# A change to a kernel

A Trainium2 kernel in raw Bass. Each change is traced through the code before it is run; then its result is given, and at the end why.

## The inputs

From the reference program:

~~~python
D_MODEL = 1024
BATCH = 1
SEQ = 256
DEPTH = 1
N_META = 16
EPS = 1e-5
SSD_HEAD_DIM = 64
SSD_WIDTH = D_MODEL
SSD_HEADS = SSD_WIDTH // SSD_HEAD_DIM
SSD_GROUPS = 2
SSD_STATE = 128
SSD_CONV = 4
SSD_CHUNK = 128
GLA_HEADS = 4
GLA_K_WIDTH = D_MODEL // 2
GLA_V_WIDTH = D_MODEL
GLA_KEY_DIM = GLA_K_WIDTH // GLA_HEADS
GLA_VAL_DIM = GLA_V_WIDTH // GLA_HEADS
GLA_RANK = 16
GLA_TAU = 16.0
GLA_CHUNK = 16
MIX_WIDTH = SSD_WIDTH + GLA_V_WIDTH
XBC_WIDTH = SSD_WIDTH + 2 * SSD_GROUPS * SSD_STATE
IN_WIDTH = SSD_WIDTH + XBC_WIDTH + SSD_HEADS + 2 * GLA_K_WIDTH + 2 * GLA_V_WIDTH + GLA_RANK
N_EXPERTS = 32
TOP_K = 4
D_FF = D_MODEL
SWIGLU_LIMIT = 7.0
SWIGLU_ALPHA = 1.702
MOE_BLOCK = 256
kernel_name = "hymba_ssd_gla_moe_block"
_drawn_inputs = setup_inputs
def setup_inputs(seed: int = 0) -> dict:
    key = jax.random.key(seed)
    ks = jax.random.split(key, 24)
    f32 = jnp.float32
    nrm = lambda k, shape, scale: jax.random.normal(k, shape, f32) * scale
    dt = jnp.exp(jax.random.uniform(ks[6], (DEPTH, SSD_HEADS), f32)
                 * (math.log(0.1) - math.log(1e-3)) + math.log(1e-3))
    return {
        'x': nrm(ks[0], (BATCH, SEQ, D_MODEL), 1.0),
        'meta_tokens': nrm(ks[1], (N_META, D_MODEL), 1.0),
        'mix_norm_w': 1.0 + nrm(ks[2], (DEPTH, D_MODEL), 0.02),
        'w_in': nrm(ks[3], (DEPTH, D_MODEL, IN_WIDTH), D_MODEL ** -0.5),
        'conv_w': nrm(ks[4], (DEPTH, SSD_CONV, XBC_WIDTH), SSD_CONV ** -0.5),
        'conv_b': nrm(ks[5], (DEPTH, XBC_WIDTH), 0.01),
        'dt_bias': dt + jnp.log(-jnp.expm1(-dt)),
        'a_log': jnp.log(jax.random.uniform(ks[7], (DEPTH, SSD_HEADS), f32, 1.0, 16.0)),
        'd_skip': 1.0 + nrm(ks[8], (DEPTH, SSD_HEADS), 0.1),
        'ssd_norm_w': 1.0 + nrm(ks[9], (DEPTH, SSD_WIDTH), 0.02),
        'w_decay_up': nrm(ks[10], (DEPTH, GLA_RANK, GLA_K_WIDTH), GLA_RANK ** -0.5),
        'b_decay': nrm(ks[11], (DEPTH, GLA_K_WIDTH), 0.01),
        'gla_norm_w': 1.0 + nrm(ks[12], (DEPTH, GLA_VAL_DIM), 0.02),
        'w_out': nrm(ks[13], (DEPTH, MIX_WIDTH, D_MODEL), MIX_WIDTH ** -0.5),
        'ffn_norm_w': 1.0 + nrm(ks[14], (DEPTH, D_MODEL), 0.02),
        'w_router': nrm(ks[15], (DEPTH, D_MODEL, N_EXPERTS), D_MODEL ** -0.5),
        'b_router': nrm(ks[16], (DEPTH, N_EXPERTS), 0.01),
        'w_gate_up': nrm(ks[17], (DEPTH, N_EXPERTS, D_MODEL, 2 * D_FF), D_MODEL ** -0.5),
        'b_gate_up': nrm(ks[18], (DEPTH, N_EXPERTS, 2 * D_FF), 0.01),
        'w_down': nrm(ks[19], (DEPTH, N_EXPERTS, D_FF, D_MODEL), D_FF ** -0.5),
        'b_down': nrm(ks[20], (DEPTH, N_EXPERTS, D_MODEL), 0.01),
        'final_norm_w': 1.0 + nrm(ks[21], (D_MODEL,), 0.02),
    }
def setup_inputs(seed=0):
    import zlib
    import numpy as np
    out = dict(_drawn_inputs(seed))
    spreads = {}
    factors = {'conv_b': 2.823,
     'b_decay': 5.173,
     'gla_norm_w': 2.747,
     'b_gate_up': 8.0,
     'b_down': 8.0,
     'final_norm_w': 7.57,
     'b_router': 2.935}
    for name, (base, spread) in spreads.items():
        noise = np.random.default_rng([zlib.crc32(name.encode()), seed]).standard_normal(out[name].shape)
        drawn = base * np.exp(spread * noise) if base else spread * noise
        out[name] = jnp.asarray(drawn.astype(out[name].dtype))
    for name, factor in factors.items():
        out[name] = (out[name] * factor).astype(out[name].dtype)
    return out
~~~

## The kernel

This version passes the check below. Parts that the changes do not touch are left out, as marked.

~~~python
from contextlib import ExitStack
import concourse.bass as bass
from concourse import mybir
F32 = mybir.dt.float32
F32R = mybir.dt.float32r
BF16 = mybir.dt.bfloat16
I32 = mybir.dt.int32
U32 = mybir.dt.uint32
ALU = mybir.AluOpType
ACT = mybir.ActivationFunctionType
AX_X = mybir.AxisListType.X
P = 128
D = 1024
KC = D // P
META = 16
SEQ = 256
T = META + SEQ
EPS = 1e-5
HEADS = 16
HD = 64
# ... lines 21 to 28 left out
GH = 4
# ... lines 30 to 32 left out
NE = 32
# ... lines 34 to 44 left out
PACK = 416
# ... lines 46 to 59 left out
def hybrid_moe_kernel(nc, x, meta, mix_w, w_in, conv_w, conv_b, dt_bias, a_log, d_skip, ssd_w, w_up,
                      b_decay, gla_w, w_out, ffn_w, w_router, b_router, w_gu, b_gu, w_dn, b_dn, fin_w, out):
    with ExitStack() as ctx:
        def sb(name, shape, dt=F32):
            return ctx.enter_context(nc.sbuf_tensor(name, shape, dt))
        def sem(name):
            return ctx.enter_context(nc.semaphore(name))
# ... lines 67 to 76 left out
        ident = sb("ident", [P, P])
        ones = sb("ones", [P, P])
        minmask = sb("minmask", [P, PACK])
# ... lines 80 to 85 left out
        ssx = sb("ssx", [P, 8])
        one_col = sb("one_col", [P, 2 * GH - 1])
        one_row = sb("one_row", [GH, GH, P])
# ... lines 89 to 108 left out
        junk = reg_r[:, 0:D]
        headrow = reg_r[0:HEADS, D:3 * D].rearrange("p (h n) -> p h n", h=HEADS)
# ... lines 111 to 113 left out
        spread = reg_m[0:HEADS, 4 * T + 512:4 * T + 512 + D]
        dtT = reg_q[0:HEADS, 0:384]
        alr = reg_q[0:RANK, 384:384 + T]
        x_rows = reg_x[:, 0:2 * D].rearrange("p (t n) -> p t n", t=2)
        meta_rows = reg_x[0:META, 2 * D:3 * D]
# ... lines 119 to 137 left out
        xn = reg_c[:, 0:2 * D].rearrange("p (t n) -> p t n", t=2)
# ... lines 139 to 145 left out
        finw = reg_m[:, 0:D]
# ... lines 147 to 155 left out
        before = tmp[:, 1, 0:P]
# ... lines 157 to 170 left out
        rank = router_tile(NE + 1)
        rt = router_tile(NE)
        gatesT = reg_m[0:NE, D:D + SEQ]
        most = sb("most", [P, 1], I32)
        bk = [ctx.enter_context(nc.psum_tensor(f"bank{i}", [P, 512], F32)) for i in range(8)]
        x_in = sem("x_in")
        par_in = sem("par_in")
        small_in = sem("small_in")
        wsm_in = sem("wsm_in")
        ffnw_in = sem("ffnw_in")
        x_again = sem("x_again")
# ... lines 182 to 187 left out
        consts = sem("consts")
# ... lines 189 to 192 left out
        ssx_a = sem("ssx_a")
        ssx_v = sem("ssx_v")
        x_norm = sem("x_norm")
# ... lines 196 to 213 left out
        cols_v = sem("cols_v")
# ... lines 215 to 277 left out
        gt_a = sem("gt_a")
        at_t = sem("at_t")
# ... lines 280 to 285 stand in the diff
        fin_a = sem("fin_a")
        stored = sem("stored")
        def panel_halves(n):
# ... lines 289 to 292 left out
                return w[:, 0:4, :], w[:, 4:8, :]
            w = slot[:, (m % 4) * D:(m % 4 + 1) * D]
# ... lines 295 to 300 stand in the diff
            if i >= MRING:
# ... lines 302 to 309 left out
        def sweeps(eng, one_sweep, most_ready):
# ... lines 311 to 313 left out
            with eng.If(count > SLOTS):
# ... lines 315 to 325 stand in the diff
            sp.dma_start(small_cols[:, :, 0:HEADS],
                         w_in[0, :, DT0:Q0].rearrange("(k p) n -> p k n", p=P)).then_inc(wsm_in, 16)
            sp.dma_start(small_cols[:, :, HEADS:],
                         w_in[0, :, ALR0:ALR0 + RANK].rearrange("(k p) n -> p k n", p=P)).then_inc(wsm_in, 16)
            sp.wait_ge(par_in, 6 * 16)
            sp.wait_ge(small_in, 4 * 16)
            for f in range(MIX_FILLS):
                if f == NP + 1:
                    sp.wait_ge(y_v, 8)
                    sp.dma_start(ffnw, ffn_w.broadcast_to([P, D])).then_inc(ffnw_in, 16)
                    sp.wait_ge(kx_t, NCH - 1)
                    sp.dma_start(x_rows, x[0].rearrange("(t p) n -> p t n", p=P)).then_inc(x_again, 16)
                if f == NP + 3:
                    sp.dma_start(bdn, b_dn[0]).then_inc(late_in, 16)
                    sp.wait_ge(vt_t, 6)
                    sp.wait_ge(zeroed, 1)
                    sp.dma_start(bgu[0:NE, :], b_gu[0]).then_inc(late_in, 16)
                if f >= MRING:
                    sp.wait_ge(pj_full, FIRST + 4 * (f - MRING + 1))
                if f < NP:
                    c = PANELS[f]
                    sp.dma_start(ring[:, f % MRING, :].rearrange("p (k n) -> p k n", k=KC),
                                 w_in[0, :, c:c + 512].rearrange("(k p) n -> p k n", p=P)).then_inc(filled[f % MRING], 16)
                else:
                    r = (f - NP) * 512
                    sp.dma_start(ring[:, f % MRING, :].rearrange("p (k n) -> p k n", k=4),
                                 w_out[0, r:r + 512, :].rearrange("(k p) n -> p k n", p=P)).then_inc(filled[f % MRING], 16)
            sp.wait_ge(z_v, 16)
            sp.dma_start(wr, w_router[0].rearrange("(k p) n -> p k n", p=P)).then_inc(router_in, 16)
            sp.dma_start(br, b_router.broadcast_to([P, NE])).then_inc(router_in, 16)
            def sweep(p):
                with sp.Fori(0, NE) as e:
                    for i in range(RING):
                        slot, full, _ = chunk_slot(i)
                        sp.wait_ge(used, e * RING + (p * NE * RING + i + 1))
                        if i >= MRING and isinstance(p, int):
                            sp.wait_ge(wo_t, 16)
# ... lines 363 to 365 left out
                        else:
                            src = w_dn[0, bass.ds(e, 1), (i - 4) * 512:(i - 3) * 512, :].rearrange("o (k p) n -> p (o k) n", p=P)
                            dst = slot.rearrange("p (k n) -> p k n", k=4)
                        sp.dma_start(dst, src).then_inc(full, 16)
            sweeps(sp, sweep, MOST)
            sp.wait_ge(fin_v, 4)
            sp.dma_start(out[0].rearrange("(t p) n -> p t n", p=P), xn).then_inc(stored, 16)
            sp.wait_ge(stored, 16)
        @block.gpsimd
        def _(pool):
            g = nc.gpsimd
            g.memset(ident[:, :], 0.0).then_inc(consts, 1)
            g.memset(ones[:, :], 1.0).then_inc(consts, 1)
            g.memset(par_rows[:, :], 0.0).then_inc(consts, 1)
            pool.wait_ge(consts, 3)
            g.affine_select(out=ident[:, :], in_=ident[:, :], compare_op=ALU.not_equal, fill=1.0, base=0,
                            pattern=[[-1, P]], channel_multiplier=1).then_inc(consts, 1)
            g.memset(minmask[:, :], 0.0).then_inc(consts, 1)
            g.memset(one_col[:, :], 0.0).then_inc(consts, 1)
            g.memset(resets, 1.0).then_inc(consts, 1)
            pool.wait_ge(consts, 7)
            g.memset(one_col[:, GH - 1:GH], 1.0).then_inc(consts, 1)
            for t, base in enumerate((META, 0, 0)):
                cols, _ = tile_queries(t)
                g.affine_select(out=minmask[:, cols], in_=minmask[:, cols], compare_op=ALU.is_ge, fill=-CAUSAL, base=base,
                                pattern=[[1, TILES[t][1]]], channel_multiplier=-1).then_inc(consts, 1)
            g.affine_select(out=resets.rearrange("p (c n) -> p c n", n=CH), in_=resets.rearrange("p (c n) -> p c n", n=CH),
                            compare_op=ALU.is_gt, fill=0.0, base=0, pattern=[[0, GH * NCH], [1, CH]],
                            channel_multiplier=0).then_inc(consts, 1)
            g.iota(slot_no[:, :, :], [[0, 2], [1, SLOTS]], base=0, channel_multiplier=0,
                   allow_small_or_imprecise_dtypes=True).then_inc(consts, 1)
            g.iota(expert_no[:, :], [[1, NE]], base=0, channel_multiplier=0,
                   allow_small_or_imprecise_dtypes=True).then_inc(consts, 1)
# ... lines 399 to 406 left out
            for n in range(FIRST, NPJ + 16):
                low_half(n)
                c = n - ZZ - 2
                if 0 <= c < 8:
# ... lines 411 to 413 left out
                    g.tensor_tensor(sq[:, c % 2, :], mixed[:, c, :], mixed[:, c, :], ALU.mult).then_inc(sq_g, 1)
# ... lines 415 to 427 left out
            g.dma_start(finw, fin_w.unsqueeze(0).broadcast_to([P, D])).then_inc(finw_in, 16)
        @block.tensor
        def _(pe):
            mm = nc.tensor.matmul
            tr = nc.tensor.transpose
            pe.wait_ge(consts, 4)
            pe.wait_ge(par_in, 6 * 16)
            tr(bk[7][:, 0:P], par_rows[:, :], ident[:, :]).then_inc(par_t, 1)
            for n in range(6):
                t = n // 2
                pe.wait_ge(x_norm, t + 1)
                if n >= 2:
# ... lines 440 to 449 stand in the diff
                pe.wait_ge({"R": raw_v, "V": pj_v, "A": pj_a}[owner], freed(n - 2, owner))
            def split_mm(o, w_parts, u_parts, first, final, marks=()):
                (w0, w1), (u0, u1) = w_parts, u_parts
                for ins, mark in zip((mm(o, w0, u0, start=first, stop=False), mm(o, w0, u1, start=False, stop=False)), marks):
                    ins.then_inc(mark, 1)
                return mm(o, w1, u0, start=False, stop=final)
# ... lines 456 to 464 left out
            pe.wait_ge(cols_v, 1)
            pe.wait_ge(small_in, 64)
            for c in range(8):
                last = mm(bk[7][:, P + c:P + c + 1], spread[:, c * P:(c + 1) * P], small[0:HEADS, 3:4], start=True, stop=True)
            last.then_inc(par_t, 1)
            def decay_up():
                pe.wait_ge(pj_a, 1)
                pe.wait_ge(small_in, 64)
                for h in range(GH):
                    mm(bk[2 + h][:, 0:T], wup[:, h * P:(h + 1) * P], alr, start=True, stop=True).then_inc(dec_t, 1)
            def key_columns():
                pe.wait_ge(cols_v, 3)
# ... lines 477 to 480 left out
            def c_times_b():
                pe.wait_ge(silu_a, 4)
                pe.wait_ge(dec_v, GH)
# ... lines 484 to 501 left out
            def head_step(s):
                if s < HEADS:
                    if s >= 2:
                        pe.wait_ge(seg_v, 3 * (s - 1))
                    else:
                        pe.wait_ge(dec_v, GH)
                        pe.wait_ge(cols_v, 4)
                    mm(bk[2 + s % 2][:, 0:SEQ], headrow[:, s, :], acsT[:, META:T], start=True, stop=True).then_inc(bc_t, 1)
# ... lines 510 to 565 left out
            def sum_squares(c):
                pe.wait_ge(sq_g, c + 1)
                if c == 0:
                    pe.wait_ge(xs_v, 6)
                    pe.wait_ge(consts, ALL_CONSTS)
# ... lines 571 to 578 left out
            def spread_rstd(which):
                pe.wait_ge(o_a, 8)
                for i in which:
# ... lines 582 to 584 left out
                    mm(bk[b][:, half * SEQ:(half + 1) * SEQ], one_row[:, row, :], rstd[:, kind, :],
                       start=True, stop=True).then_inc(rstd_t, 1)
            for n in range(FIRST, NPJ):
                m = n - FIRST
                bank_free(n)
                t0 = 0 if n < QQ or KK <= n < ZZ else META
# ... lines 591 to 603 left out
                    last.then_inc((half_t, pj_full)[half], 1)
                if n == 12:
# ... lines 606 to 612 stand in the diff
                        xs_rows(g)
                for s in HEAD_STEPS.get(n, ()):
# ... lines 615 to 628 left out
            for k in range(16):
# ... lines 630 to 633 left out
                for i, (half, t) in enumerate(order):
# ... lines 635 to 640 left out
                        last.then_inc(half_t if k < 15 else tile_t, 1)
                    if i == 2 and k in (3, 7, 11):
# ... lines 643 to 648 stand in the diff
                for j in range(4):
                    c = (4 * half + j) * P
                    last = tr(bk[i][:, j * P:(j + 1) * P], xn[:, t, c:c + P], ident[:, :])
                last.then_inc(xt_t, 1)
            pe.wait_ge(router_in, 32)
            for t, sem_x in enumerate((xt_a, xt_v)):
                pe.wait_ge(sem_x, 2)
                for k in range(KC):
                    last = mm(bk[0][:, t * NE:(t + 1) * NE], xnT[:, k, t * P:(t + 1) * P], wr[:, k, :],
# ... lines 658 to 661 left out
            mm(bk[1][:, 0:NE], before[:, :], chosen[:, 0, :], start=True, stop=True)
            mm(bk[1][:, NE:2 * NE], ones[:, :], chosen[:, 0, :], start=True, stop=False)
            mm(bk[1][:, NE:2 * NE], before[:, :], chosen[:, 1, :], start=False, stop=True)
            mm(bk[2][:, 0:NE], ones[:, :], chosen[:, 0, :], start=True, stop=False)
            mm(bk[2][:, 0:NE], ones[:, :], chosen[:, 1, :], start=False, stop=True).then_inc(rank_t, 1)
# ... lines 667 to 688 left out
            def sweep(p):
# ... lines 690 to 695 left out
                with pe.Fori(0, NE) as e:
# ... lines 697 to 723 left out
                    for j in range(4):
                        last = tr(bk[3][:, j * P:(j + 1) * P], actS[:, j * P:(j + 1) * P], ident[:, :])
# ... lines 726 to 728 left out
                    for i in range(4, 6):
# ... lines 730 to 732 left out
                        for j in range(4):
                            for half in range(2):
                                last = mm(bk[2][half * SLOTS:(half + 1) * SLOTS, :], actT[:, j, i - 4, :],
# ... lines 736 to 739 left out
                    for t in range(2):
                        for half in range(2):
                            r = half * SLOTS
                            last = mm(bk[4 + 2 * t + half][:, :], gT[r:r + SLOTS, t * P:(t + 1) * P], yS[r:r + SLOTS, :],
# ... lines 744 to 749 stand in the diff
        def _(act):
            a = nc.scalar
            def copy(out, in_):
                return a.activation(out, in_, ACT.Copy)
            warmed = [0]
            def table_for(function):
                warmed[0] += 1
                a.activation(small[0:1, 8 + warmed[0]:9 + warmed[0]], ones[0:1, 0:1], function)
            act.wait_ge(consts, 3)
# ... lines 759 to 766 left out
                r += n
            act.dma_start(small[0:HEADS, 0:1], dt_bias.rearrange("a h -> h a")).then_inc(small_in, 16)
# ... lines 769 to 788 stand in the diff
                    copy(wsm_parts[:, 0, :], wsm).then_inc(wsm_a, 1)
            def high_halves(n):
# ... lines 791 to 838 left out
            for n in range(QQ, NPJ):
# ... lines 840 to 864 left out
                for i in OT_STEPS.get(n, ()):
# ... lines 866 to 868 left out
                    a.activation(sq_gla[:, i % 2, :], bk[2 + i % 2][:, 0:SEQ], ACT.Square).then_inc(sqg_a, 1)
                    copy(mixed[:, 8 + i, :], bk[2 + i % 2][:, 0:SEQ]).then_inc(o_a, 1)
                if n == GG + 3:
                    for i in range(2):
                        act.wait_ge(ms_v, i + 1)
                        a.activation(rstd[:, i, :], rstd[:, i, :], ACT.Sqrt).then_inc(ms_a, 1)
# ... lines 875 to 881 left out
            spare = reg_r[:, 2 * D:3 * D]
            table_for(ACT.Sqrt)
# ... lines 884 to 890 stand in the diff
                copy(xnT[:, 4 * i:4 * i + 4, 0:P], bk[i][:, :].rearrange("p (k n) -> p k n", k=4)).then_inc(xt_a, 1)
            for t in range(2):
                act.wait_ge(xn_v, t + 1)
                copy(parts[:, 0, t, :], xn[:, t, :]).then_inc(part_a, 1)
            table_for(ACT.Exp)
# ... lines 896 to 899 left out
            for t in range(2):
                a.activation(ge[:, t, :], m8[:, t, 0:TOPK], ACT.Exp, bias=ssx[:, 4 + t:5 + t]).then_inc(top_a, 1)
            table_for(ACT.Sigmoid)
            def sweep(p):
                act.wait_ge(gath_t, p * (NE + 1) + 1)
                copy(xg, bk[3][:, :].rearrange("p (k s) -> p k s", k=KC)).then_inc(xg_a, 1)
                with act.Fori(0, NE) as e:
# ... lines 907 to 911 left out
                    copy(xg, bk[3][:, :].rearrange("p (k s) -> p k s", k=KC)).then_inc(xg_a, 1)
                    act.wait_ge(yd_t, e + (p * NE + 1))
                    copy(yS, bk[2][:, :]).then_inc(ys_a, 1)
            sweeps(act, sweep, MOST)
            act.wait_ge(fin_v, 1)
            for t in range(2):
                a.activation(spare, x_rows[:, t, :], ACT.Square, accum_out=ssx[:, t:t + 1]).then_inc(fin_a, 1)
                act.wait_ge(fin_a, 1 + t)
            act.wait_ge(fin_v, 2)
            a.activation(ssx[:, 2:4], ssx[:, 2:4], ACT.Sqrt).then_inc(fin_a, 1)
        @block.vector
        def _(dve):
            v = nc.vector
            links = [0]
            def link(ins):
                links[0] += 1
                ins.then_inc(v_link, 1)
                dve.wait_ge(v_link, links[0])
            v.memset(ssx[:, :], 1.0)
            v.memset(dtT, 0.0)
            v.memset(acsT[:, :], 0.0)
            link(v.memset(reg_v[:, KC * T:], 0.0))
            link(v.memset(wsm[:, KC * 32:], 0.0))
# ... lines 935 to 954 stand in the diff
            def low_half(n):
                m, b = n - FIRST, n % SPLITS
                dve.wait_ge(wh_a, 2 * m + 1)
                if m >= SPLITS:
                    dve.wait_ge(half_t, m - SPLITS + 1)
# ... lines 960 to 967 stand in the diff
                if n >= 1:
# ... lines 969 to 971 left out
                    v.tensor_tensor(wsm_parts[:, 1, :], wsm, wsm_parts[:, 0, :].bitcast(F32), ALU.subtract).then_inc(wsm_v, 1)
# ... lines 973 to 978 stand in the diff
            dve.wait_ge(pj_v, 1)
            v.scalar_tensor_tensor(dta[:, 1, :], dta[:, 0, :], -1.0, dta[:, 0, :], ALU.mult, ALU.max).then_inc(sp_v, 1)
            dve.wait_ge(par_t, 2)
            link(v.tensor_copy(par[:, 82:90], bk[7][:, P:P + 8]))
            def conv(n):
                c = conv_chunk(n)
                bank, o = bk[n % 2], xbc[:, c, :]
                dve.wait_ge(tap_a, n - B_C + 1)
                for back in (1, 2, 3):
                    tap = 8 + 12 * (3 - back) + c
                    ins = v.scalar_tensor_tensor(o[:, back:], bank[:, 0:T - back], par[:, tap:tap + 1], o[:, back:],
                                                 ALU.mult, ALU.add)
                    if back < 3:
                        link(ins)
                    else:
                        ins.then_inc(pj_v, 1)
                low_half(n + 2)
            for n in (8, 9):
                conv(n)
            dve.wait_ge(sp_a, 2)
            v.tensor_scalar(dta[:, 2, :], dta[:, 1, :], 1.0, None, ALU.add).then_inc(sp_v, 1)
# ... lines 1000 to 1005 left out
            v.scalar_tensor_tensor(dtT[:, 0:T], dta[:, 0, :], 0.0, dta[:, 3, :], ALU.max, ALU.add).then_inc(cols_v, 1)
            conv(11)
            dve.wait_ge(cols_v, 2)
            link(v.tensor_scalar(dta[:, 0, :], dtT[:, 0:T], small[0:HEADS, 2:3], -1.0, ALU.mult, ALU.mult))
            link(v.memset(dta[:, 1, :], 1.0))
            v.tensor_tensor_scan(acsT[:, 0:T], dta[:, 1, :], dta[:, 0, :], 0.0, ALU.mult, ALU.add).then_inc(cols_v, 1)
            conv(12)
            for h in range(GH):
                dve.wait_ge(dec_t, h + 1)
                v.tensor_scalar(ga[:, h * T:(h + 1) * T], bk[2 + h][:, 0:T], par[:, 76 + h:77 + h], None, ALU.add).then_inc(dec_v, 1)
            dve.wait_ge(dec_v, 4)
            v.scalar_tensor_tensor(gb, ga, -1.0, ga, ALU.mult, ALU.max).then_inc(dec_v, 1)
            conv(13)
            conv(14)
            dve.wait_ge(dec_a, 2)
            dve.wait_ge(consts, ALL_CONSTS)
            v.scalar_tensor_tensor(gc, ga, 0.0, gb, ALU.min, ALU.subtract).then_inc(dec_v, 1)
            dve.wait_ge(dec_v, 6)
            v.tensor_tensor_scan(ga, resets, gc, 0.0, ALU.mult, ALU.add).then_inc(dec_v, 1)
            dve.wait_ge(cols_t, 1)
            v.tensor_copy(keycols[:, :, :].rearrange("p a h -> p (a h)"), bk[6][:, 0:6 * HEADS]).then_inc(cols_v, 1)
            conv(15)
            conv(16)
# ... lines 1029 to 1031 left out
            v.tensor_copy(ends, g_chunks[:, :, CH - 1]).then_inc(dec_v, 1)
            dve.wait_ge(dec_v, 8)
# ... lines 1034 to 1043 stand in the diff
                v.tensor_tensor(dtx[:, t, half * 512:(half + 1) * 512].rearrange("p (h n) -> p h n", h=8),
                                bk[4 + g % 2][:, :].rearrange("p (h n) -> p h n", h=8),
                                keycols[:, 3 + t, 8 * half:8 * half + 8].unsqueeze(2).broadcast_to([P, 8, HD]),
                                ALU.mult).then_inc(xs_v, 1)
            def head_step(s):
                if s < HEADS:
                    dve.wait_ge(bc_t, s + 1)
                    if s == 0:
                        dve.wait_ge(cols_v, 4)
                    if s >= 2:
                        dve.wait_ge(m_v, s - 1)
                    for t in range(3):
                        cols, q = tile_queries(t)
                        v.scalar_tensor_tensor(seg[:, s % 2, cols], bk[2 + s % 2][:, q], keycols[:, t, s:s + 1],
                                               minmask[:, cols], ALU.subtract, ALU.min).then_inc(seg_v, 1)
                if 1 <= s <= HEADS:
# ... lines 1060 to 1063 left out
                    v.tensor_tensor(hm[:, h % 2, :], seg[:, h % 2, :], cb[:, h // 8, :], ALU.mult).then_inc(m_v, 1)
                if s >= 2 and s % 2:
                    c = (s - 3) // 2
                    dve.wait_ge(y_t, 2 * c + 2)
                    v.scalar_tensor_tensor(mixed[:, c, :], xbc[:, c, META:], par[:, 82 + c:83 + c],
                                           bk[6 + c % 2][:, 0:SEQ], ALU.mult, ALU.add).then_inc(y_v, 1)
# ... lines 1070 to 1088 left out
            def mix(c):
# ... lines 1090 to 1093 left out
                if c < 8:
                    v.scalar_tensor_tensor(mixed[:, c, :], mixed[:, c, :], par[:, 68 + c:69 + c], r,
                                           ALU.mult, ALU.mult).then_inc(mix_v, 1)
                else:
                    v.tensor_tensor(mixed[:, c, :], mixed[:, c, :], r, ALU.mult).then_inc(mix_v, 1)
            def gate_ssd(c):
                dve.wait_ge(pj_a, freed(ZZ + c, "A"))
                v.tensor_tensor(mixed[:, c, :], mixed[:, c, :], tmp[:, c % 2, :], ALU.mult).then_inc(z_v, 1)
            for n in range(QQ, NPJ):
                if n not in GLA_STEPS:
                    low_half(n + 2)
                if QQ <= n < KK:
# ... lines 1106 to 1108 left out
                    v.scalar_tensor_tensor(qd[:, h, :], bk[n % 2][:, 0:SEQ], float(P) ** -0.5, gb[:, h * T + META:(h + 1) * T],
                                           ALU.mult, ALU.mult).then_inc(pj_v, 1)
                if KK <= n < VV:
# ... lines 1112 to 1114 left out
                    v.tensor_tensor(ga[:, h * T:(h + 1) * T], bk[n % 2][:, 0:T], ga[:, h * T:(h + 1) * T], ALU.mult).then_inc(pj_v, 1)
# ... lines 1116 to 1120 left out
                if n == ZZ:
                    dve.wait_ge(y_t, HEADS)
# ... lines 1123 to 1138 left out
                if n == GG + 4:
                    for i in range(2):
                        dve.wait_ge(ms_a, i + 1)
                        v.reciprocal(rstd[:, i, :], rstd[:, i, :]).then_inc(rec_v, 1)
                if n >= GG:
# ... lines 1144 to 1146 left out
                    v.scalar_tensor_tensor(mixed[:, 8 + c, :], mixed[:, 8 + c, :], par[:, 80 + c % 2:81 + c % 2],
                                           tmp[:, n % 2, :], ALU.mult, ALU.mult).then_inc(z_v, 1)
                if n == GG + 3:
                    dve.wait_ge(ss_t, 8)
                    dve.wait_ge(ssg_t, 8)
                    for i, (b, width) in enumerate(((4, 512), (6, 256))):
                        v.tensor_scalar(rstd[:, i, :], bk[b][0:GH, 0:SEQ], 1.0 / width, EPS,
                                        ALU.mult, ALU.add).then_inc(ms_v, 1)
# ... lines 1155 to 1166 left out
            link(v.memset(gates[:, :, :], 0.0))
            dve.wait_ge(x_again, 16)
            for t, (done, count) in enumerate(((tile_t, 1), (wo_t, 16))):
                dve.wait_ge(done, count)
                for half in range(2):
                    o = x_rows[:, t, half * 512:(half + 1) * 512]
                    v.tensor_tensor(o, bk[4 + 2 * t + half][:, :], o, ALU.add).then_inc(h_v, 1)
# ... lines 1174 to 1182 stand in the diff
                dve.wait_ge(xt_t, 3 + i)
                v.tensor_copy(xnT[:, 4 * i:4 * i + 4, P:2 * P],
                              bk[2 + i][:, :].rearrange("p (k n) -> p k n", k=4)).then_inc(xt_v, 1)
            dve.wait_ge(xn_v, 2)
            for t in range(2):
                dve.wait_ge(part_a, t + 1)
                v.tensor_tensor(resid[:, t, :], xn[:, t, :], parts[:, 0, t, :], ALU.subtract).then_inc(part_v, 1)
            dve.wait_ge(lg_t, 1)
            dve.wait_ge(router_in, 32)
            link(v.tensor_tensor(lg, bk[0][:, 0:2 * NE].rearrange("p (t n) -> p t n", t=2),
                                 br.unsqueeze(1).broadcast_to([P, 2, NE]), ALU.add))
# ... lines 1194 to 1196 left out
            v.tensor_scalar(ssx[:, 4:6], m8[:, :, 0], -1.0, None, ALU.mult).then_inc(top_v, 1)
            v.max_index(i8[:, 0, :], m8[:, 0, :], lg[:, 0, :])
            link(v.max_index(i8[:, 1, :], m8[:, 1, :], lg[:, 1, :]))
            link(v.tensor_copy(i8f, i8[:, :, 0:TOPK]))
            link(v.tensor_tensor(is_choice, expert_no[:, :].unsqueeze(1).broadcast_to([P, 2 * TOPK, NE]),
                                 i8f.rearrange("p t c -> p (t c)").unsqueeze(2).broadcast_to([P, 2 * TOPK, NE]), ALU.is_equal))
            v.tensor_reduce(chosen, is_choice.rearrange("p (t c) n -> p t n c", t=2), AX_X, ALU.add).then_inc(sel_v, 1)
# ... lines 1204 to 1209 left out
            v.tensor_scalar(rank[:, :, 0:NE], rt, -1.0, None, ALU.add).then_inc(rank_v, 1)
            def gates_and_most():
# ... lines 1212 to 1217 left out
                v.tensor_reduce(gates[:, :, 0:NE], gate_of.rearrange("p (t c) n -> p t n c", t=2), AX_X, ALU.add).then_inc(gates_v, 1)
                v.tensor_reduce(ssx[:, 6:7], bk[2][:, 0:NE], AX_X, ALU.max).then_inc(table_v, 1)
                dve.wait_ge(table_v, 1)
                v.tensor_copy(most[:, :], ssx[:, 6:7]).then_inc(table_v, 1)
# ... lines 1222 to 1227 left out
            def sweep(p):
                if isinstance(p, int):
                    dve.wait_ge(rank_v, 1)
                else:
                    v.tensor_scalar(rank[:, :, :], rank[:, :, :], -float(SLOTS), None, ALU.add).then_inc(shift_v, 1)
# ... lines 1233 to 1238 left out
                with dve.Fori(0, NE) as e:
                    dve.wait_ge(gu_t, e + (p * NE + 1))
                    v.tensor_copy(esel, ident[:, bass.ds(e, 1)].broadcast_to([P, SLOTS])).then_inc(esel_v, 1)
                    dve.wait_ge(pg_t, e + (p * NE + 1))
                    for t in range(2):
                        last = v.tensor_scalar(pg[:, t, :], slot_no[:, :, :].rearrange("p a s -> p (a s)"),
                                               rank[:, t, bass.ds(e, 1)], gates[:, t, bass.ds(e, 1)], ALU.is_equal, ALU.mult)
# ... lines 1246 to 1252 left out
                    v.scalar_tensor_tensor(upS, upS, 1.0, gateS, ALU.add, ALU.mult).then_inc(clip_v, 1)
                    dve.wait_ge(clip_v, e * 3 + (p * NE * 3 + 3))
                    dve.wait_ge(sig_a, e + (p * NE + 1))
                    v.tensor_tensor(actS, upS, sigS, ALU.mult).then_inc(act_v, 1)
                    dve.wait_ge(at_t, e + (p * NE + 1))
                    v.tensor_copy(actT.rearrange("p j h s -> p (j h s)"), bk[3][:, :]).then_inc(at_v, 1)
                dve.wait_ge(comb_t, p * NE + NE)
            sweeps(dve, sweep, MOST)
            for t in range(2):
                for half in range(2):
                    o = x_rows[:, t, half * 512:(half + 1) * 512]
                    last = v.tensor_tensor(o, bk[4 + 2 * t + half][:, :], o, ALU.add)
            last.then_inc(fin_v, 1)
            dve.wait_ge(fin_a, 2)
            v.tensor_scalar(ssx[:, 2:4], ssx[:, 0:2], 1.0 / D, EPS, ALU.mult, ALU.add).then_inc(fin_v, 1)
            dve.wait_ge(fin_a, 3)
            link(v.reciprocal(ssx[:, 2:4], ssx[:, 2:4]))
            dve.wait_ge(finw_in, 16)
            for t in range(2):
                v.scalar_tensor_tensor(xn[:, t, :], x_rows[:, t, :], ssx[:, 2 + t:3 + t], finw, ALU.mult, ALU.mult).then_inc(fin_v, 1)
_INS = ['x', 'meta_tokens', 'mix_norm_w', 'w_in', 'conv_w', 'conv_b', 'dt_bias', 'a_log', 'd_skip', 'ssd_norm_w',
        'w_decay_up', 'b_decay', 'gla_norm_w', 'w_out', 'ffn_norm_w', 'w_router', 'b_router', 'w_gate_up',
        'b_gate_up', 'w_down', 'b_down', 'final_norm_w']
_OUTS = [((1, SEQ, D), 'float32')]
# ... lines 1277 to 1294 left out
~~~

## The check

Each version is built for the chip and then run in the instruction-level simulator with its race detector on. The run must end, and the outputs must be finite and agree with the reference within bounds. A version can fail by a data race, a semaphore race, a deadlock, NaN or inf, wrong values, a read of memory that it has not written, or a refusal by the build. The simulator fills memory that was never written with NaN and refuses most reads of bytes that still belong to an earlier tile.

## Change 1, to the kernel above

~~~diff
--- before.py
+++ after.py
@@ -280,6 +280,7 @@
         at_v = sem("at_v")
         yd_t = sem("yd_t")
         ys_a = sem("ys_a")
+        comb0_t = sem("comb0_t")
         comb_t = sem("comb_t")
         shift_v = sem("shift_v")
         fin_v = sem("fin_v")
@@ -295,6 +296,8 @@
             return w[:, 0:512].rearrange("p (k c) -> p k c", k=4), w[:, 512:D].rearrange("p (k c) -> p k c", k=4)
         def halves(t, b):
             return (t[:, b, 0:512].rearrange("p (k c) -> p k c", k=4), t[:, b, 512:D].rearrange("p (k c) -> p k c", k=4))
+        def token_group(t):
+            return (META + t * P, P) if t < 2 else (0, META)
         def conv_chunk(n):
             return n - B_C + 8 if n < XS else n - XS
         def chunk_slot(i):
@@ -315,11 +318,13 @@
                 with eng.Fori(1, SWEEPS) as p:
                     one_sweep(p)
         ALL_CONSTS = 14
+        BRIDGE = 9
         MOST = 3
         block = ctx.enter_context(nc.Block())
         @block.sync
         def _(sp):
-            sp.dma_start(x_rows, x[0].rearrange("(t p) n -> p t n", p=P)).then_inc(x_in, 16)
+            for t in range(2):
+                sp.dma_start(x_rows[:, t, :], x[0, t * P:(t + 1) * P, :]).then_inc(x_in, 16)
             sp.dma_start(meta_rows, meta).then_inc(x_in, 16)
             sp.wait_ge(cleared, 1)
             small_cols = wsm[:, 0:KC * 32].rearrange("p (k n) -> p k n", k=KC)
@@ -440,10 +445,10 @@
                     pe.wait_ge(raw_v, n - 1)
                 for j in range(4):
                     c = (4 * (n % 2) + j) * P
-                    if t == 0:
+                    if t == 2:
                         last = tr(bk[n % 2][:, j * P:j * P + META], meta_rows[:, c:c + P], ident[0:META, 0:META])
                     else:
-                        last = tr(bk[n % 2][:, j * P:(j + 1) * P], x_rows[:, t - 1, c:c + P], ident[:, :])
+                        last = tr(bk[n % 2][:, j * P:(j + 1) * P], x_rows[:, t, c:c + P], ident[:, :])
                 last.then_inc(pj_full, 1)
             def bank_free(n):
                 owner = OWNER[n - 2]
@@ -606,7 +611,7 @@
                     decay_up()
                 if n == 14:
                     key_columns()
-                if n == 18:
+                if n == 19:
                     c_times_b()
                 if n in (20, 21):
                     for g in range(3 * (n - 20), 3 * (n - 19)):
@@ -643,6 +648,8 @@
                         last.then_inc(used, 1)
                     if i == 3:
                         last.then_inc(wo_t, 1)
+            for i in range(BRIDGE):
+                mm(bk[0][:, 0:PACK], ident[:, :], minmask[:, :], start=True, stop=True)
             for i in range(4):
                 t, half = i // 2, i % 2
                 pe.wait_ge(xn_v, t + 1)
@@ -744,6 +751,8 @@
                                       start=False, stop=False, skip_group_check=True)
                             if t == half == 0:
                                 last.then_inc(used, 1)
+                            if (t, half) == (0, 1):
+                                last.then_inc(comb0_t, 1)
                     last.then_inc(comb_t, 1)
             sweeps(pe, sweep, MOST)
         @block.scalar
@@ -769,20 +778,30 @@
             act.dma_start(small[0:HEADS, 1:2], a_log.rearrange("a h -> h a")).then_inc(small_in, 16)
             act.dma_start(small[0:HEADS, 3:4], d_skip.rearrange("a h -> h a")).then_inc(small_in, 16)
             act.dma_start(wup, w_up[0]).then_inc(small_in, 16)
-            act.wait_ge(x_in, 32)
+            table_for(ACT.Sqrt)
             act.wait_ge(cleared, 1)
-            a.activation(junk[0:META, :], meta_rows, ACT.Square, accum_out=ssx[0:META, 0:1]).then_inc(ssx_a, 1)
-            for t in range(2):
-                act.wait_ge(ssx_a, t + 1)
-                a.activation(junk, x_rows[:, t, :], ACT.Square, accum_out=ssx[:, 1 + t:2 + t]).then_inc(ssx_a, 1)
-            act.wait_ge(ssx_v, 1)
-            a.activation(ssx[:, 3:6], ssx[:, 3:6], ACT.Sqrt).then_inc(ssx_a, 1)
+            def row_squares(i):
+                act.wait_ge(x_in, 16 * (i + 1))
+                if i < 2:
+                    a.activation(junk, x_rows[:, i, :], ACT.Square, accum_out=ssx[:, i:i + 1]).then_inc(ssx_a, 1)
+                else:
+                    a.activation(junk[0:META, :], meta_rows, ACT.Square, accum_out=ssx[0:META, 2:3]).then_inc(ssx_a, 1)
+            def row_root(i):
+                act.wait_ge(ssx_v, i + 1)
+                a.activation(ssx[:, 3 + i:4 + i], ssx[:, 3 + i:4 + i], ACT.Sqrt).then_inc(ssx_a, 1)
+            row_squares(0)
+            act.wait_ge(ssx_a, 1)
+            row_squares(1)
+            row_root(0)
+            act.wait_ge(ssx_a, 2)
+            row_squares(2)
+            row_root(1)
+            row_root(2)
             act.wait_ge(small_in, 64)
             a.activation(small[0:HEADS, 2:3], small[0:HEADS, 1:2], ACT.Exp).then_inc(sp_a, 1)
             for n in range(6):
                 act.wait_ge(raw_v, n + 1)
-                w = META if n < 2 else P
-                c = 0 if n < 2 else META + (n // 2 - 1) * P
+                c, w = token_group(n // 2)
                 copy(uh[:, 4 * (n % 2):4 * (n % 2) + 4, c:c + w], u_raw[:, 4 * (n % 2):4 * (n % 2) + 4, c:c + w]).then_inc(high_a, 1)
                 if n == 1:
                     act.wait_ge(wsm_in, 32)
@@ -884,7 +903,7 @@
             for t in range(2):
                 act.wait_ge(h_v, 2 * t + 2)
                 a.activation(spare, x_rows[:, t, :], ACT.Square, accum_out=ssx[:, t:t + 1]).then_inc(ssx_a, 1)
-                act.wait_ge(ssx_v, 2 + t)
+                act.wait_ge(ssx_v, 4 + t)
                 a.activation(ssx[:, 2 + t:3 + t], ssx[:, 2 + t:3 + t], ACT.Sqrt).then_inc(ssx_a, 1)
             for i in range(2):
                 act.wait_ge(xt_t, i + 1)
@@ -935,20 +954,22 @@
             v.memset(dta[:, 1, :], 1.0).then_inc(cleared, 1)
             dve.wait_ge(par_t, 1)
             link(v.tensor_copy(par[:, :], bk[7][:, 0:P]))
-            dve.wait_ge(ssx_a, 3)
-            v.tensor_scalar(ssx[:, 3:6], ssx[:, 0:3], 1.0 / D, EPS, ALU.mult, ALU.add).then_inc(ssx_v, 1)
-            dve.wait_ge(ssx_a, 4)
-            link(v.reciprocal(ssx[:, 3:6], ssx[:, 3:6]))
-            v.tensor_scalar(meta_rows, meta_rows, ssx[0:META, 3:4], None, ALU.mult).then_inc(x_norm, 1)
-            for t in range(2):
-                v.tensor_scalar(x_rows[:, t, :], x_rows[:, t, :], ssx[:, 4 + t:5 + t], None, ALU.mult).then_inc(x_norm, 1)
-            dve.wait_ge(consts, 4)
-            v.tensor_copy(spread.rearrange("p (h n) -> p h n", h=HEADS),
-                          ident[0:HEADS, 0:HEADS].unsqueeze(2).broadcast_to([HEADS, HEADS, HD]))
-            v.tensor_copy(one_row[:, :, :], ident[0:GH, 0:GH].unsqueeze(2).broadcast_to([GH, GH, P]))
-            v.tensor_copy(headrow[:, :, :], ident[0:HEADS, 0:HEADS].unsqueeze(2).broadcast_to([HEADS, HEADS, P])).then_inc(cols_v, 1)
+            def row_mean(i):
+                dve.wait_ge(ssx_a, (1, 2, 4)[i])
+                v.tensor_scalar(ssx[:, 3 + i:4 + i], ssx[:, i:i + 1], 1.0 / D, EPS, ALU.mult, ALU.add).then_inc(ssx_v, 1)
+            def row_scale(i):
+                dve.wait_ge(ssx_a, (3, 5, 6)[i])
+                link(v.reciprocal(ssx[:, 3 + i:4 + i], ssx[:, 3 + i:4 + i]))
+                rows, n = (x_rows[:, i, :], P) if i < 2 else (meta_rows, META)
+                v.tensor_scalar(rows, rows, ssx[0:n, 3 + i:4 + i], None, ALU.mult).then_inc(x_norm, 1)
+            row_mean(0)
+            row_mean(1)
+            row_scale(0)
+            row_mean(2)
+            row_scale(1)
+            row_scale(2)
             def low_u(n):
-                k0, c, w = 4 * (n % 2), 0 if n < 2 else META + (n // 2 - 1) * P, META if n < 2 else P
+                k0, (c, w) = 4 * (n % 2), token_group(n // 2)
                 dve.wait_ge(high_a, n + 1)
                 v.tensor_tensor(ul[:, k0:k0 + 4, c:c + w], u_raw[:, k0:k0 + 4, c:c + w],
                                 uh[:, k0:k0 + 4, c:c + w].bitcast(F32), ALU.subtract).then_inc(low_v, 1)
@@ -960,8 +981,7 @@
                 v.tensor_tensor(halves(wl, b)[0], panel_halves(n)[0], halves(wh, b)[0].bitcast(F32), ALU.subtract).then_inc(wl_v, 1)
             for n in range(6):
                 t, k0 = n // 2, 4 * (n % 2)
-                w = META if t == 0 else P
-                c = 0 if t == 0 else META + (t - 1) * P
+                c, w = token_group(t)
                 dve.wait_ge(pj_full, n + 1)
                 v.tensor_tensor(u_raw[:, k0:k0 + 4, c:c + w], bk[n % 2][:, :].rearrange("p (k n) -> p k n", k=4)[:, :, 0:w],
                                 par[:, k0:k0 + 4].unsqueeze(2).broadcast_to([P, 4, w]), ALU.mult).then_inc(raw_v, 1)
@@ -973,6 +993,11 @@
             low_u(5)
             low_half(FIRST)
             low_half(FIRST + 1)
+            dve.wait_ge(consts, 4)
+            v.tensor_copy(spread.rearrange("p (h n) -> p h n", h=HEADS),
+                          ident[0:HEADS, 0:HEADS].unsqueeze(2).broadcast_to([HEADS, HEADS, HD]))
+            v.tensor_copy(one_row[:, :, :], ident[0:GH, 0:GH].unsqueeze(2).broadcast_to([GH, GH, P]))
+            v.tensor_copy(headrow[:, :, :], ident[0:HEADS, 0:HEADS].unsqueeze(2).broadcast_to([HEADS, HEADS, P])).then_inc(cols_v, 1)
             dve.wait_ge(pj_full, 7)
             dve.wait_ge(small_in, 64)
             v.tensor_scalar(dta[:, 0, :], bk[0][0:HEADS, 0:T], small[0:HEADS, 0:1], None, ALU.add).then_inc(pj_v, 1)
@@ -1034,10 +1059,10 @@
             v.tensor_tensor(g_chunks, ends.unsqueeze(2).broadcast_to([P, GH * NCH, CH]), g_chunks, ALU.subtract).then_inc(dec_v, 1)
             for n in (17, 18):
                 conv(n)
+            conv(19)
             for g in range(2):
                 dve.wait_ge(cb_t, g + 1)
                 v.tensor_copy(cb[:, g, :], bk[4 + g][:, 0:PACK]).then_inc(cb_v, 1)
-            conv(19)
             def xs_rows(g):
                 t, half = g // 2, g % 2
                 dve.wait_ge(xs_t, g + 1)
@@ -1174,9 +1199,9 @@
             dve.wait_ge(ffnw_in, 16)
             for t in range(2):
                 r = ssx[:, 2 + t:3 + t]
-                dve.wait_ge(ssx_a, 5 + 2 * t)
+                dve.wait_ge(ssx_a, 7 + 2 * t)
                 v.tensor_scalar(r, ssx[:, t:t + 1], 1.0 / D, EPS, ALU.mult, ALU.add).then_inc(ssx_v, 1)
-                dve.wait_ge(ssx_a, 6 + 2 * t)
+                dve.wait_ge(ssx_a, 8 + 2 * t)
                 link(v.reciprocal(r, r))
                 v.scalar_tensor_tensor(xn[:, t, :], x_rows[:, t, :], r, ffnw, ALU.mult, ALU.mult).then_inc(xn_v, 1)
             for i in range(2):
~~~

### Trace

1. The hunks, in order.
- New semaphore `comb0_t`.
- New helper `token_group(t)`: t=0 → (16,128), t=1 → (144,128), t=2 → (0,16).
- `BRIDGE = 9`. The x load is split into two DMAs, so three DMAs (x tile 0, x tile 1, meta) each add 16 to `x_in`.
- PE transposes: meta becomes group t=2 and x tiles become t=0,1, in `bk[n % 2]`.
- `c_times_b` moves from n=18 to n=19 (banks 4 and 5).
- Nine bridge matmuls go into `bk[0][:, 0:PACK]` from `ident` and `minmask`.
- `comb0_t` is incremented at (t, half) = (0, 1).
- ACT: early `table_for(ACT.Sqrt)`; `act.wait_ge(x_in, 32)` is removed; `row_squares`/`row_root` use `ssx` columns 0..5.
- ACT high copies use `token_group`; the later `ssx_v` wait goes from 2+t to 4+t.
- DVE: `row_mean`/`row_scale`; `low_u` and the `u_raw` loop use `token_group`; the `spread`, `one_row` and `headrow` copies move after `low_half(FIRST + 1)`; `conv(19)` goes before the `cb` copies; later `ssx_a` waits become 7+2t and 8+2t.

2. `x_in` before the change. Two DMAs fed it, x and meta, for a total of 32, and ACT waited for 32. Only the full total satisfies that wait, so it proved both transfers landed.

3. `x_in` after. SP issues three DMAs back to back: `for t in range(2): sp.dma_start(x_rows[:, t, :], ...).then_inc(x_in, 16)` and then `sp.dma_start(meta_rows, meta).then_inc(x_in, 16)`. No SP wait stands between them, so all three can be in flight. ACT runs `act.wait_ge(x_in, 16 * (i + 1))`, that is 16, 32 and 48.

Does 16 prove that x tile 0 landed? Each x DMA has 128 partitions, so it uses 16 engines and each engine posts +1. The meta DMA has 16 rows and also spreads over 16. The Trainium skill's page on DMA bandwidth and descriptors states that with two DMAs in flight on one semaphore, a wait for 16·(k+1) can pass before DMA k has fully landed, because the later DMA's early engine completions fill the count. Example: engines 0 to 14 finish tile 0 (15), engine 0 finishes tile 1 (16), and the wait passes while engine 15's partitions of tile 0 are still unwritten. The wait for 32 is open in the same way through meta's increments. Only 48 is a full total.

4. Does anything else order those reads? ACT's other wait before `row_squares(0)` is `act.wait_ge(cleared, 1)`, which DVE increments after memsets and which says nothing of the load. `row_squares(0)` reads `x_rows[:, 0, :]` directly afterwards. Issue from one SP queue is not completion order: the same page says completion is not FIFO per issuing engine. DVE's `row_scale(0)` then writes `x_rows[:, 0, :]` on the strength of `ssx_a`, which derives from the same ambiguous wait. No printed line closes this. The printed groups `par_in` 6*16, `small_in` 64, `wsm_in` 32 and `router_in` 32, each with several DMAs on one semaphore, wait for the full count of their group; the waits for 16 and 32 on `x_in` do not.

5. `ssx_a` by hand. ACT: square 0 → 1, square 1 → 2, root 0 → 3 (after `ssx_v` 1), square 2 → 4, root 1 → 5 (after `ssx_v` 2), root 2 → 6 (after `ssx_v` 3). DVE: mean 0 waits 1, mean 1 waits 2, scale 0 waits 3, mean 2 waits 4, scale 1 waits 5, scale 2 waits 6. Each wait names the increment it needs, and there is no cycle. Later totals: ACT's second use raises 7, 8, 9, 10, against DVE's 7+2t and 8+2t. `ssx_v` is 3 after the prologue, so 4+t is right.

6. `row_mean(2)` reads all 128 rows of column 2, but only 16 are accumulated. `v.memset(ssx[:, :], 1.0)` fills the rest, so they are finite, and `row_scale(2)` uses `ssx[0:META, ...]`. `junk` is overwritten by successive squares: `act.wait_ge(ssx_a, 1)` and `act.wait_ge(ssx_a, 2)` stand before squares 1 and 2.

7. Group order. PE at n=0,1 waits `x_norm` 1 (x tile 0), at n=2,3 waits 2 (tile 1), at n=4,5 waits 3 (meta). DVE normalises in that order. The drain reads `[:, :, 0:w]`, with w=16 for n=4,5, exactly the columns written. The two x groups and meta cover columns 0..271. The high copy and `low_u` use the same offsets.

8. Moved `spread`/`headrow` copies. PE reads `spread` after `pe.wait_ge(cols_v, 1)`, and that increment moved along with `headrow`. Does moving it behind `low_half(FIRST + 1)` make a cycle? That call waits for `wh_a` from ACT, and `half_t` only for `m >= SPLITS`, so m=0,1 need no PE result if SPLITS is 2; its line is left out. Whether another tensor shares those bytes in the meantime also lies in lines left out.

9. `c_times_b` at n=19. PE increments `half_t` and `pj_full` of panel 19 before the call. DVE's `conv(19)` ahead of the copies therefore depends on panel 19, not on `cb`. The copies still wait `cb_t` 1 and 2. No cycle is visible.

10. Bridge. 416 fp32 columns are 1664 bytes, inside one 2 KiB bank, and each matmul has `start=True`. Could a reader of `bk[0]` still be active? The final projections' results pass through ACT and DVE into `mixed`, which the preceding output matmuls consume; their exact waits are left out. The following transposes into `bk[0]` are on the same engine. `minmask` is guarded by `pe.wait_ge(consts, ALL_CONSTS)` in `sum_squares`.

11. `comb0_t` is incremented on a matmul other than the one carrying `used`, and no printed line waits on it, so it blocks nothing. The added `table_for` shifts the scratch columns of `small` by one; that tensor's width is left out.

12. Weighing. The counts, group order and moved blocks hold on the printed lines. The one fault is that ACT's waits for 16 and 32 on `x_in` can be met by increments of different unordered DMAs. It is met at the first square, before any other changed work. An unordered read of `x_rows` follows from it, but the ambiguous semaphore wait is the primary form. The forecast is a semaphore race on `x_in`.

Verdict before the run: it fails with a semaphore race (chance of passing: 13 in 100).

### Result

The version failed with a semaphore race.

~~~text
SemaphoreRace: Activation (I-3008) waits for semaphore $100 x_in >= 16, which can be met by SP (I-55) (incremented it to 16) and also by SP (I-57) (incremented it to 48): on hardware the wait may pass after either.
~~~

## Trying a fix

Step 3 found it: the message's Activation wait `x_in >= 16` can be met by SP's I-55, counted to 16, or I-57, counted to 48, the third load. The wait for 32 has the same slip; one semaphore per load cures both and keeps the split.

~~~diff
--- before.py
+++ after.py
@@ -174,5 +174,5 @@
         most = sb("most", [P, 1], I32)
         bk = [ctx.enter_context(nc.psum_tensor(f"bank{i}", [P, 512], F32)) for i in range(8)]
-        x_in = sem("x_in")
+        x_in = [sem(f"x_in{i}") for i in range(3)]
         par_in = sem("par_in")
         small_in = sem("small_in")
@@ -325,6 +325,6 @@
         def _(sp):
             for t in range(2):
-                sp.dma_start(x_rows[:, t, :], x[0, t * P:(t + 1) * P, :]).then_inc(x_in, 16)
-            sp.dma_start(meta_rows, meta).then_inc(x_in, 16)
+                sp.dma_start(x_rows[:, t, :], x[0, t * P:(t + 1) * P, :]).then_inc(x_in[t], 16)
+            sp.dma_start(meta_rows, meta).then_inc(x_in[2], 16)
             sp.wait_ge(cleared, 1)
             small_cols = wsm[:, 0:KC * 32].rearrange("p (k n) -> p k n", k=KC)
@@ -782,5 +782,5 @@
             act.wait_ge(cleared, 1)
             def row_squares(i):
-                act.wait_ge(x_in, 16 * (i + 1))
+                act.wait_ge(x_in[i], 16)
                 if i < 2:
                     a.activation(junk, x_rows[:, i, :], ACT.Square, accum_out=ssx[:, i:i + 1]).then_inc(ssx_a, 1)
~~~

Each semaphore now has one DMA, so 16 is its full total and no other load can fill the count. The square of each group therefore follows its own data, and DVE's scaling follows through `ssx_a`. Two more semaphores are needed, and a use of `x_in` in left-out lines would break. The moved `headrow` copies and the bridge rest partly on left-out lines and could hide a second fault; a pass is likely. Chance of passing: 86 in 100.

The patched version passed the check.

The run confirms that one semaphore per load removes the race and that no second fault was hidden behind it; the patched version was not run on a chip. The patch costs two semaphores and keeps the split and the row order. The forecast's doubts over left-out uses of `x_in`, the moved copies and the bridge did not come true, though no run tested those hunks alone.

## Why change 1 failed

The deciding rule is in the Trainium skill's page on DMA bandwidth and descriptors: the engines of a DMA finish independently, so a shared count can fill from a later DMA before the earlier one has landed. Before the change, `act.wait_ge(x_in, 32)` asked for the full total of the two loads, and that protected these lines.

By that page a chip could be harmed: the first square could read rows of `x_rows` that had not landed. No chip run shows it.

The trace in hindsight. The forecast was right. Step 3 decided it, and step 4 found no other line ordering the load before the square. Step 4 counts only `act.wait_ge(cleared, 1)` as ACT's other wait and passes over the printed `act.wait_ge(consts, 3)`; that one counts increments of GpSimd's instructions and says nothing of the load either, so the conclusion stands. Step 12 is wrong that the wait comes before any other changed work, since the added `table_for(ACT.Sqrt)` stands ahead of it on ACT. Steps 8, 10 and 11 rested partly on left-out lines (`SPLITS`, the projection waits, the width of `small`) and said so. The patched version keeps every other hunk of the change, so its pass settles those doubts as far as the simulator's check goes.

To carry over. When one load is split into several DMAs that share a semaphore and a consumer begins to wait for each piece, check that every wait is for the full total of the DMAs in flight; a prefix such as 16 of 48 does not prove the first piece landed. Either each piece in flight has its own semaphore, or a later piece is issued only after the earlier one's full count, or after the consumer's wait has passed.
